# A change to a kernel

A Trainium2 kernel in raw Bass. Each change is traced through the code before it is run; then its result is given, and at the end why.

## The inputs

From the reference program:

~~~python
D_MODEL = 1024
BATCH = 1
SEQ = 512
DEPTH = 1
CHUNK = 64
N_MEM = 256
EPS = 1e-6
A_HEADS = 16
A_KV_HEADS = 2
A_HEAD_DIM = 64
A_GROUP = A_HEADS // A_KV_HEADS
WINDOW = 128
WIN_CHUNKS = WINDOW // CHUNK
KEY_SPAN = WIN_CHUNKS * CHUNK
REL_BUCKETS = 32
REL_MAX_DIST = WINDOW
X_HEADS = 4
X_HEAD_DIM = 128
POOL_WINDOWS = (2, 4, 8, 16)
POOL_GROUPS = len(POOL_WINDOWS)
POOL_GROUP_DIM = 128
POOL_WIDTH = POOL_GROUPS * POOL_GROUP_DIM
N_BRANCH = 3
D_FF = -(-8 * D_MODEL // 768) * 256
A_Q = A_HEADS * A_HEAD_DIM
A_KV = A_KV_HEADS * A_HEAD_DIM
X_Q = X_HEADS * X_HEAD_DIM
IN_COLS = A_Q + 2 * A_KV + X_Q + POOL_WIDTH + N_BRANCH * D_MODEL
kernel_name = "hybrid_swa_sink_pool_memxattn_block"
_drawn_inputs = setup_inputs
def setup_inputs(seed: int = 0) -> dict:
    key = jax.random.key(seed)
    ks = jax.random.split(key, 24)
    f32 = jnp.float32
    def nrm(k, shape, fan_in):
        return jax.random.normal(k, shape, f32) * (fan_in ** -0.5)
    def gain(k, shape):
        return jnp.ones(shape, f32) + 0.02 * jax.random.normal(k, shape, f32)
    L = DEPTH
    return {
        "x": jax.random.normal(ks[0], (BATCH, SEQ, D_MODEL), f32),
        "mem": jax.random.normal(ks[1], (BATCH, N_MEM, D_MODEL), f32),
        "norm_mix_pre": gain(ks[2], (L, D_MODEL)),
        "norm_mix_post": gain(ks[3], (L, D_MODEL)),
        "norm_mem": gain(ks[4], (L, D_MODEL)),
        "w_in": nrm(ks[5], (L, D_MODEL, IN_COLS), D_MODEL),
        "rel_bias": 0.1 * jax.random.normal(ks[6], (REL_BUCKETS, A_HEADS), f32),
        "attn_sinks": 0.5 * jax.random.normal(ks[7], (L, A_HEADS), f32),
        "w_mem_kv": nrm(ks[8], (L, D_MODEL, 2 * X_Q), D_MODEL),
        "w_pool_map": nrm(ks[9], (L, POOL_GROUPS, POOL_GROUP_DIM, POOL_GROUP_DIM), POOL_GROUP_DIM),
        "pool_scale": gain(ks[10], (L, POOL_WIDTH)),
        "w_branch_a": nrm(ks[11], (L, A_Q, D_MODEL), A_Q),
        "w_branch_x": nrm(ks[12], (L, X_Q, D_MODEL), X_Q),
        "w_branch_p": nrm(ks[13], (L, POOL_WIDTH, D_MODEL), POOL_WIDTH),
        "w_out": nrm(ks[14], (L, D_MODEL, D_MODEL), D_MODEL),
        "norm_ffn_pre": gain(ks[15], (L, D_MODEL)),
        "norm_ffn_post": gain(ks[16], (L, D_MODEL)),
        "w_ffn_gate": nrm(ks[17], (L, D_MODEL, D_FF), D_MODEL),
        "w_ffn_up": nrm(ks[18], (L, D_MODEL, D_FF), D_MODEL),
        "w_ffn_down": nrm(ks[19], (L, D_FF, D_MODEL), D_FF),
    }
def setup_inputs(seed=0):
    import zlib
    import numpy as np
    out = dict(_drawn_inputs(seed))
    spreads = {}
    factors = {'norm_mix_pre': 3.073,
     'norm_mix_post': 3.653,
     'norm_mem': 8.0,
     'rel_bias': 14.997,
     'attn_sinks': 64.0,
     'pool_scale': 9.841,
     'norm_ffn_pre': 3.447,
     'norm_ffn_post': 51.976}
    for name, (base, spread) in spreads.items():
        noise = np.random.default_rng([zlib.crc32(name.encode()), seed]).standard_normal(out[name].shape)
        drawn = base * np.exp(spread * noise) if base else spread * noise
        out[name] = __import__('jax').numpy.asarray(drawn.astype(out[name].dtype))
    for name, factor in factors.items():
        out[name] = (out[name] * factor).astype(out[name].dtype)
    return out
~~~

## The kernel

This version passes the check below. Parts that the changes do not touch are left out, as marked.

~~~python
import math
from contextlib import ExitStack
import numpy as np
import concourse.bass as bass
from concourse import mybir
F32 = mybir.dt.float32
F32R = mybir.dt.float32r
BF16 = mybir.dt.bfloat16
ALU = mybir.AluOpType
ACT = mybir.ActivationFunctionType
AX_X = mybir.AxisListType.X
P = 128
SEQ, D, N_MEM = 512, 1024, 256
TT, MT, KT = SEQ // P, N_MEM // P, D // P
CHUNK = 64
NC_ = SEQ // CHUNK
A_HEADS, HD, GROUPS = 16, 64, 2
KEYS = 2 * CHUNK
X_HEADS = 4
POOL_WINDOWS = (2, 4, 8, 16)
PAD = 16
# ... lines 22 to 29 left out
QX_COL = V_COL + P
PIN_COL = QX_COL + X_HEADS * P
GATE_COL = PIN_COL + 4 * P
A_UNITS = GROUPS * NC_
X_UNITS = X_HEADS * 2
# ... lines 35 to 41 stand in the diff
    rel = np.arange(-(KEYS - 1), CHUNK)[::-1]
    nb, n = REL_BUCKETS // 2, np.abs(rel)
    exact = nb // 2
    large = exact + (np.log(np.maximum(n, 1) / exact) / np.log(KEYS / exact) * (nb - exact)).astype(np.int32)
    ids = (rel > 0) * nb + np.where(n < exact, n, np.minimum(large, nb - 1))
    cuts = [0] + [i for i in range(1, len(ids)) if ids[i] != ids[i - 1]] + [len(ids)]
    return [(a, b, int(ids[a])) for a, b in zip(cuts, cuts[1:])]
def plan():
    steps = [[("mem", h)] for h in range(2 * X_HEADS)]
# ... lines 51 to 61 left out
    first = steps.index([("pin", 0)])
# ... lines 63 to 68 left out
    stream += [("out", k) for k in range(4, KT)]
# ... lines 70 to 72 left out
def encoder_block(nc, x, mem, g_mix_pre, g_mix_post, g_mem, w_in, rel_bias, sinks, w_mem_kv, w_pool_map,
                  pool_scale, w_branch_a, w_branch_x, w_branch_p, w_out, g_ffn_pre, g_ffn_post,
# ... lines 75 to 78 left out
    tile_no = {t: n for n, t in enumerate(tiles)}
    step_end = np.cumsum([len(s) for s in steps]).tolist()
    at_stream = {g: n for n, g in enumerate(stream)}
    UNIT0 = steps.index([("q", 5)])
    copied_kinds = ("mem", "k", "v", "q", "qx", "pin", "gate")
# ... lines 84 to 87 left out
    def ap(t, offset, pattern):
        return bass.AP(t.tensor, t.offset + offset, pattern)
    def row_bcast(v, n=D):
        return ap(v, 0, [[0, P], [1, n]])
    BASE = 16512
    def sb(name, kb, shape, dt=F32):
        return nc.alloc_sbuf_tensor_at(name, shape, dt, offset=BASE + int(kb * KB))
    raw = [sb(f"raw{i}", 8 * i, [P, 2, 1024]) for i in range(2)]
    narrow_at = [16, 24, 32, 196]
    w_hi = [sb(f"w_hi{i}", a, [P, 8, P], F32R) for i, a in enumerate(narrow_at)]
# ... lines 98 to 104 stand in the diff
    bias = sb("bias", 104.5, [P, GROUPS, 4, KEYS])
    mv = sb("mv", 108.5, [P, MT, X_HEADS, P])
    probs = [sb(f"probs{i}", 112.5 + 2 * i, [P, 4, P]) for i in range(2)]
    probsT = sb("probsT", 116.5, [P, 4, P])
    pooled = [sb(f"pooled{i}", 118.5 + 2.0625 * i, [P, PAD + SEQ]) for i in range(4)]
    vT = sb("vT", 118.5, [P, CHUNK + SEQ])
    mrg_hi, mrg_lo = sb("mrg_hi", 96, [P, KT, SEQ], F32R), sb("mrg_lo", 112, [P, KT, SEQ], F32R)
    oa_hi, oa_lo = sb("oa_hi", 128, [P, 8, SEQ], F32R), sb("oa_lo", 144, [P, 8, SEQ], F32R)
# ... lines 113 to 120 stand in the diff
    rel_row = sb("rel_row", 180, [A_HEADS, 192])
    bias_back = sb("bias_back", 184, [P, GROUPS, 4, KEYS])
    relT = sb("relT", 181, [A_HEADS, REL_BUCKETS])
    qx = sb("qx", 192, [P, X_HEADS, SEQ])
    mk = sb("mk", 200, [P, X_HEADS, N_MEM])
    mixed = [sb(f"mixed{i}", 192 + 2 * i, [P, SEQ]) for i in range(2)]
    part = sb("part", 200, [P, SEQ])
    out_at = [40, 48, 56, 64, 72, 80, 88, 196]
    wo_hi = [sb(f"wo_hi{k}", a, [P, D], F32R) for k, a in enumerate(out_at)]
    wo_lo = [sb(f"wo_lo{k}", a + 4, [P, D], F32R) for k, a in enumerate(out_at)]
# ... lines 131 to 139 stand in the diff
    down_at = [188, 16, 24, 32, 196, 148, 156, 164, 172]
    ND = len(down_at)
    wd_hi = [sb(f"wd_hi{k}", a, [P, D], F32R) for k, a in enumerate(down_at)]
    wd_lo = [sb(f"wd_lo{k}", a + 4, [P, D], F32R) for k, a in enumerate(down_at)]
# ... lines 144 to 155 stand in the diff
    minus_half, warm = small("minus_half", [P, 1]), small("warm", [P, 1])
    part_meansq = small("part_meansq", [P, 26])
    meansq = small("meansq", [P, 20])
    rstd = small("rstd", [P, 20])
    row_max = [small(f"row_max{i}", [P, 4]) for i in range(2)]
    neg_max = [small(f"neg_max{i}", [P, 4]) for i in range(2)]
    sink_gap = [small(f"sink_gap{i}", [P, 4]) for i in range(2)]
    row_sum = [small(f"row_sum{i}", [P, 4]) for i in range(2)]
    denom = [small(f"denom{i}", [P, 4]) for i in range(2)]
    inv_denom = [small(f"inv_denom{i}", [P, 4]) for i in range(2)]
    assert small_at[0] <= 207.8
    rel_dram = nc.dram_tensor("rel_scratch", [A_HEADS, 192], F32, kind="Internal").ap()
    NORM_MEM, NORM_X, NORM_MIX, NORM_POST = 0, MT, MT + TT, MT + 3 * TT
    norm_parts = [1] * NORM_MIX + [2, 1] * TT + [2] * TT
    norm_part = [sum(norm_parts[:n]) for n in range(len(norm_parts))]
    with ExitStack() as ctx:
        pair = [ctx.enter_context(nc.psum_tensor(f"pair{i}", [P, 2, SEQ], F32)) for i in range(4)]
        def bk(i):
            return pair[i // 2][:, i % 2, :]
        def row_banks(t):
            return pair[PAIR_OF[t]][:, :, :].rearrange("p a b -> p (a b)")
        def row_bank(t, h):
            return bk(2 * PAIR_OF[t] + h)
        scores = pair[2]
        def sem(name):
            return ctx.enter_context(nc.semaphore(name))
        raw_in = [sem(f"raw_in{i}") for i in range(2)]
        mem_loaded = [sem(f"mem_loaded{i}") for i in range(MT)]
        x_loaded = [sem(f"x_loaded{i}") for i in range(TT)]
        x_again = [sem(f"x_again{i}") for i in range(TT)]
        gain_loaded = {n: sem(f"gain_{n}") for n in ("mem", "pre", "post", "ffn_pre", "ffn_post")}
        rel_loaded, rel_built, rel_saved, bias_loaded = (sem(n) for n in ("rel_loaded", "rel_built", "rel_saved", "bias_loaded"))
# ... lines 188 to 196 stand in the diff
        o_full, o_hi_done, o_split = sem("o_full"), sem("o_hi_done"), sem("o_split")
        pool_diff_ready, map_hi_done = sem("pool_diff_ready"), sem("map_hi_done")
        sigmoid_ready, mixed_ready, mrg_hi_done, mrg_split = (sem(n) for n in ("sigmoid_ready", "mixed_ready", "mrg_hi_done", "mrg_split"))
        out_full, rows_gained, x1_ready = sem("out_full"), sem("rows_gained"), sem("x1_ready")
        ffn_full, silu_ready, prod_ready, f_hi_done, f_split = (sem(n) for n in ("ffn_full", "silu_ready", "prod_ready", "f_hi_done", "f_split"))
        down_used, down_full, result_ready, stored = (sem(n) for n in ("down_used", "down_full", "result_ready", "stored"))
# ... lines 203 to 207 left out
        def chunk_halves(first):
# ... lines 209 to 214 left out
            else:
# ... lines 216 to 218 left out
                if t == "mem":
                    v, col = w_mem_v, P * i
                elif t == "a":
                    v, col = wa_v, P * i
                elif t == "gate":
                    v, col = w_in_v, GATE_COL + D * (i % 6 // 2) + 2 * P * (i // 6)
# ... lines 225 to 241 left out
        def wait_split_free(eng, s):
# ... lines 243 to 245 left out
            elif kind == "out" and n < 4:
                eng.wait_ge(tile_full, tile_no[("gate", 23)] + 1)
            elif kind == "out":
                eng.wait_ge(tile_full, len(tiles))
                eng.wait_ge(mrg_split, KT)
            elif kind == "ffn" and n < 3:
                eng.wait_ge(tile_full, len(tiles))
            elif kind == "ffn" and n == 3:
                eng.wait_ge(out_full, TT)
            elif kind == "ffn":
                eng.wait_ge(ffn_full, n - 3)
            elif kind == "down" and n == 0:
                eng.wait_ge(rows_turned, E_V + 2 * TT)
            elif kind == "down" and n < 4:
                eng.wait_ge(ffn_full, 2 * FT - 4 + n)
            elif kind == "down" and n < ND:
                eng.wait_ge(ffn_full, 2 * FT)
            elif kind == "down":
                eng.wait_ge(down_used, n - ND + 1)
        def split_hi(eng, s):
# ... lines 266 to 268 left out
            eng.activation(split_at(s)[0], raw_view(s), ACT.Copy).then_inc(weights_hi, 1)
        def split_lo(eng, s):
            eng.wait_ge(weights_hi, s + 1)
            hi, lo = split_at(s)
            eng.tensor_tensor(lo, raw_view(s), hi.bitcast(F32), ALU.subtract).then_inc(weights_split, 1)
# ... lines 274 to 279 left out
        def o_at(u, hi):
            kind, a, b = unit_of(u)
            if kind == "a":
                return (oa_hi if hi else oa_lo)[:, 4 * a:4 * a + 4, CHUNK * b:CHUNK * b + CHUNK]
            return (ox_hi if hi else ox_lo)[:, a, 2 * P * b:2 * P * b + 2 * P]
# ... lines 285 to 293 stand in the diff
        E_MEM, E_X = 2 * MT, 2 * MT + 2 * TT
        E_MV, E_V = E_X + 2, E_X + 4
        block = ctx.enter_context(nc.Block())
        @block.sync
        def _(sp):
            chunks = len(stream) // 2
            def load_chunk(c):
                if c >= 2:
                    sp.wait_ge(weights_split, 2 * c - 2)
                for h, src in enumerate(chunk_halves(stream[2 * c])):
                    dst = raw[c % 2][:, h, :]
                    if len(src.shape) == 3:
                        dst = dst.rearrange("p (k n) -> p k n", k=4)
                    sp.dma_start(dst, src).then_inc(raw_in[c % 2], 16)
            for m in range(MT):
                sp.dma_start(mem_in[:, m, :], mem[P * m:P * m + P, :]).then_inc(mem_loaded[m], 16)
            load_chunk(0)
            load_chunk(1)
            for t in range(TT):
                sp.dma_start(x_in[:, t, :], x[P * t:P * t + P, :]).then_inc(x_loaded[t], 16)
            for half in range(2):
                sp.dma_start(sink[64 * half:64 * half + 64, :, :], ap(sinks, 8 * half, [[0, 64], [4, 2], [1, 4]]))\
                  .then_inc(smalls_loaded, 16)
            sp.dma_start(scale_p[:, :], pool_scale).then_inc(smalls_loaded, 16)
            for c in range(2, 6):
                load_chunk(c)
            sp.dma_start(w_map[:, :, :], w_pool_map.rearrange("g c d -> c g d")).then_inc(smalls_loaded, 16)
            sp.wait_ge(rel_built, 1)
            sp.dma_start(rel_dram, rel_row[:, :]).then_inc(rel_saved, 16)
            for i in range(4 * GROUPS):
                if i % 3 == 0:
                    load_chunk(6 + i // 3)
                if i == 0:
                    sp.wait_ge(rel_saved, 16)
                g, pr = divmod(i, 4)
                for half in range(2):
                    head = 8 * g + 4 * (pr % 2) + pr // 2 + 2 * half
                    sp.dma_start(bias_back[64 * half:64 * half + 64, g, pr, :],
                                 ap(rel_dram, 192 * head, [[1, CHUNK], [1, KEYS]])).then_inc(bias_loaded, 16)
            last_out = at_stream[("out", KT - 1)] // 2
            for c in range(9, chunks):
                load_chunk(c)
                if c == last_out:
                    sp.wait_ge(tile_full, len(tiles))
# ... lines 338 to 343 stand in the diff
            for t in range(TT):
                for h in range(2):
                    sp.wait_ge(result_ready, 2 * t + h + 1)
                    sp.dma_start(out[P * t:P * t + P, 512 * h:512 * h + 512], x1[:, t, 512 * h:512 * h + 512])\
                      .then_inc(stored, 16)
            sp.wait_ge(stored, 32 * TT)
# ... lines 350 to 355 stand in the diff
            pool.wait_ge(pool_chain, 1)
            pool.affine_select(out=ident[:, :], in_=ident[:, :], compare_op=ALU.not_equal, fill=1.0, base=0,
                               pattern=[[-1, P]], channel_multiplier=1).then_inc(consts_ready, 1)
            pool.memset(k_dup[:, :, 0:CHUNK], 0.0).then_inc(pads_ready, 1)
            pool.memset(vT[:, 0:CHUNK], 0.0).then_inc(pads_ready, 1)
            pool.wait_ge(consts_ready, PAD + 2)
# ... lines 362 to 366 left out
            def inverse_rms(n):
                c = norm_part[n]
                pool.wait_ge(squares_summed, c + 1)
                link(pool.tensor_scalar(meansq[:, n:n + 1], part_meansq[:, c:c + 1], 1.0, EPS, ALU.mult, ALU.add))
# ... lines 371 to 373 left out
                pool.tensor_tensor(rstd[:, n:n + 1], meansq[:, n:n + 1], minus_half[:, :], ALU.pow)\
                    .then_inc(rstd_ready, 1)
            for n in range(MT + TT):
                inverse_rms(n)
            pool.wait_ge(rows_turned, E_V)
            for i in range(4):
                pool.memset(pooled[i][:, 0:PAD], 0.0).then_inc(pads_ready, 1)
            pool.wait_ge(pads_ready, 6)
            for g, w in enumerate(POOL_WINDOWS):
                src = pooled[g % 2]
# ... lines 384 to 386 left out
                cur, d, n = src, 1, 0
                while d < w:
                    nxt = pooled[2 + n % 2]
                    link(pool.tensor_tensor(nxt[:, PAD:], cur[:, PAD:], cur[:, PAD - d:PAD + SEQ - d], ALU.add))
                    cur, d, n = nxt, 2 * d, n + 1
                diff = pooled[2 + n % 2]
                link(pool.tensor_scalar(diff[:, PAD:], cur[:, PAD:], 1.0 / w, 0.0, ALU.mult, ALU.add))
                link(pool.tensor_tensor(diff[:, PAD:PAD + w - 1], cur[:, PAD:PAD + w - 1], inv_count[:, 0:w - 1], ALU.mult))
                pool.tensor_tensor(diff[:, PAD:], diff[:, PAD:], src[:, PAD:], ALU.subtract).then_inc(pool_diff_ready, 1)
            for n in range(NORM_MIX, NORM_MIX + 3 * TT):
                inverse_rms(n)
        def diff_at(g):
# ... lines 399 to 406 stand in the diff
            def mean_square(src, n, scratch, h=0):
                c = norm_part[n] + h
                act.activation(scratch, src, ACT.Square, scale=1.0 / math.sqrt(D),
# ... lines 410 to 417 stand in the diff
                    act.wait_ge(o_full, u)
                act.activation(probsT[:, :, :], as4(bk(6)), ACT.Copy).then_inc(probsT_ready, 1)
            def exps(u):
                kind, a, b = unit_of(u)
# ... lines 422 to 428 left out
                else:
                    act.wait_ge(probs_turned, u - 1)
                    flat = pr[:, :, :].rearrange("p (t m) k -> p t (m k)", t=2)
                    for i in range(2):
                        ins = act.activation(flat[:, i, :], scores[:, i, 0:N_MEM], ACT.Exp,
# ... lines 434 to 436 left out
            def o_hi(u):
                act.wait_ge(o_full, u + 1)
                act.activation(o_at(u, True), o_psum(u), ACT.Copy).then_inc(o_hi_done, 1)
            def take(t):
                kind, i = t
                n = tile_no[t]
                src = bk(n % 4)
                act.wait_ge(tile_full, n + 1)
                if kind == "mem":
                    dst = mk[:, i, :] if i < X_HEADS else mvT[:, i - X_HEADS, :]
                    act.activation(dst, src[:, 0:N_MEM], ACT.Copy).then_inc(tile_copied, 1)
                elif kind == "k":
                    act.wait_ge(pads_ready, 2)
                    for g in range(GROUPS):
                        for half in range(2):
                            ins = act.activation(k_dup[64 * half:64 * half + 64, g, CHUNK:],
                                                 src[64 * g:64 * g + 64, :], ACT.Copy)
                    ins.then_inc(tile_copied, 1)
                elif kind == "v":
                    act.activation(vT[:, CHUNK:], src, ACT.Copy).then_inc(tile_copied, 1)
                elif kind == "q":
                    act.activation(q[:, i // 2, :, i % 2, :], src.rearrange("p (c t) -> p c t", c=NC_), ACT.Copy)\
                        .then_inc(tile_copied, 1)
                elif kind == "qx":
                    act.activation(qx[:, i, :], src, ACT.Copy).then_inc(tile_copied, 1)
                elif kind == "pin":
                    if i >= 2:
                        act.wait_ge(pool_diff_ready, i - 1)
                    act.wait_ge(rows_turned, E_V)
                    act.activation(pooled[i % 2][:, PAD:], src, ACT.Copy).then_inc(tile_copied, 1)
                elif kind == "gate":
                    if i >= 12:
                        act.wait_ge(mrg_split, 2 * (i // 6) - 2)
                    act.activation(gates[:, i % 12, :], src, ACT.Copy).then_inc(tile_copied, 1)
                elif kind == "map":
                    act.activation(op_hi[:, i, :], src, ACT.Copy, scale=scale_p[:, i:i + 1]).then_inc(map_hi_done, 1)
# ... lines 473 to 478 left out
            def merged_hi(j):
                act.wait_ge(mixed_ready, j + 1)
                act.activation(mrg_hi[:, j, :], mixed[j % 2][:, :], ACT.Copy).then_inc(mrg_hi_done, 1)
            for m in range(MT):
                act.wait_ge(mem_loaded[m], 16)
                mean_square(mem_in[:, m, :], NORM_MEM + m, square0[:, :])
            split_hi(act, 0)
            for e in range(E_MEM):
# ... lines 487 to 489 left out
            for s in range(NS):
                u = s - UNIT0
                if s < TT:
                    act.wait_ge(x_loaded[s], 16)
                    mean_square(x_in[:, s, :], NORM_X + s, square0[:, :])
# ... lines 495 to 507 left out
                if 1 <= s < 5:
                    for e in range(E_MEM + 2 * (s - 1), E_MEM + 2 * s):
                        turn_hi(e)
                if 0 <= u < UNITS:
                    exps(u)
                if steps[s][0][0] == "a":
                    sigmoids(steps[s][0][1])
            for j in (KT - 2, KT - 1):
# ... lines 516 to 524 stand in the diff
                done += 1
            for t in range(TT):
                if t >= 1:
                    h2_hi(t - 1)
                act.wait_ge(out_full, t + 1)
                for h in range(2):
                    mean_square(row_bank(t, h), NORM_MIX + 2 * t, square1[:, 0:512], h)
                act.wait_ge(x1_ready, t + 1)
                mean_square(x1[:, t, :], NORM_MIX + 2 * t + 1, square1[:, :])
# ... lines 534 to 538 left out
            h2_hi(TT - 1)
            for e in range(2 * FT):
# ... lines 541 to 544 left out
                if i < 2:
                    if f >= 1:
                        act.wait_ge(prod_ready, 2 * f - 1 + i)
                    act.activation(silu[i][:, :], bk(i), ACT.Silu).then_inc(silu_ready, 1)
                else:
                    n = 2 * f + i - 2
                    act.wait_ge(prod_ready, n + 1)
                    act.activation(f_hi[:, n, :], prod[i - 2][:, :], ACT.Copy).then_inc(f_hi_done, 1)
# ... lines 553 to 555 left out
            for t in range(TT):
                for h in range(2):
                    act.wait_ge(down_full, 2 * t + h + 1)
                    mean_square(row_bank(t, h), NORM_POST + t, square1[:, 0:512], h)
        @block.vector
        def _(dve):
            chain = [0]
            def link(ins):
# ... lines 564 to 583 stand in the diff
                dve.wait_ge(scores_full, u + 1)
                if kind == "a":
                    if u == 0:
                        dve.wait_ge(bias_loaded, 16 * 16)
                        v = bias_back[:, :, :, :]
# ... lines 589 to 593 left out
                    dve.scalar_tensor_tensor(out=pr[:, :, :].rearrange("p (a b) k -> p a b k", a=2),
# ... lines 595 to 597 left out
                                             op0=ALU.mult, op1=ALU.add).then_inc(scores_read, 1)
# ... lines 599 to 603 left out
                    dve.tensor_tensor(sink_gap[u % 2][:, :], sink[:, a, :], mx[:, :], ALU.subtract)
                    dve.tensor_scalar(neg_max[u % 2][:, :], mx[:, :], -1.0, None, ALU.mult).then_inc(neg_max_ready, 1)
                else:
                    link(dve.tensor_reduce(mx[:, 0:2], scores[:, :, 0:N_MEM], AX_X, ALU.max))
                    dve.tensor_scalar(neg_max[u % 2][:, 0:2], mx[:, 0:2], -X_SCALE, None, ALU.mult)\
                       .then_inc(neg_max_ready, 1)
            def normalise(u):
# ... lines 611 to 617 left out
                else:
                    link(dve.reciprocal(r[:, 0:2], row_sum[u % 2][:, 0:2]))
                    v, n, w = pr[:, :, :].rearrange("p (t m) k -> p t (m k)", t=2), 2, N_MEM
                dve.tensor_tensor(v, v, r[:, 0:n].unsqueeze(2).to_broadcast([P, n, w]), ALU.mult)\
                   .then_inc(probs_ready, 1)
            def o_lo(u):
                dve.wait_ge(o_hi_done, u + 1)
                dve.tensor_tensor(o_at(u, False), o_psum(u), o_at(u, True).bitcast(F32), ALU.subtract)\
                   .then_inc(o_split, 1)
            def map_lo(g):
                dve.wait_ge(map_hi_done, g + 1)
                dve.scalar_tensor_tensor(out=op_lo[:, g, :], in0=bk(tile_no[("map", g)] % 4), scalar=scale_p[:, g:g + 1],
                                         in1=op_hi[:, g, :].bitcast(F32), op0=ALU.mult, op1=ALU.subtract)\
                   .then_inc(tile_merged, 1)
            def merge(t):
                kind, j = t
                n = tile_no[t]
                b = "axp".index(kind)
# ... lines 636 to 640 left out
                dst = mixed[j % 2] if kind == "a" else part
                dve.tensor_tensor(dst[:, :], bk(n % 4), gate, ALU.mult).then_inc(tile_merged, 1)
                dve.wait_ge(tile_merged, merged_no[t])
                if kind != "a":
                    ins = dve.tensor_tensor(mixed[j % 2][:, :], mixed[j % 2][:, :], part[:, :], ALU.add)
                    if kind == "p":
                        link(ins)
                    else:
                        ins.then_inc(mixed_ready, 1)
            def merged_lo(j):
                dve.wait_ge(mrg_hi_done, j + 1)
# ... lines 652 to 668 stand in the diff
                if 0 <= u - 2 < UNITS:
                    o_lo(u - 2)
                if s >= 2 and steps[s - 2][0][0] == "p":
                    merged_lo(steps[s - 2][0][1])
                if 0 <= u < UNITS:
                    maxima(u)
                while done < stream_upto(s):
# ... lines 676 to 682 stand in the diff
                            map_lo(t[1])
# ... lines 684 to 691 stand in the diff
                    dve.wait_ge(rel_loaded, 16)
                    ranges = bucket_ranges()
                    for n, (a, b, bucket) in enumerate(ranges):
                        ins = dve.tensor_copy(rel_row[:, a:b], relT[:, bucket:bucket + 1].to_broadcast([A_HEADS, b - a]))
                        if n == len(ranges) - 1:
                            ins = dve.memset(rel_row[:, b:192], 0.0)
                    ins.then_inc(rel_built, 1)
                if s == 11:
                    for e in range(E_X, E_V):
                        dve.wait_ge(rows_turned, e + 1)
                        if e < E_MV:
                            dst = mv[:, e - E_X, :, :]
                        else:
                            dst = v_c[:, 4 * (e - E_MV):4 * (e - E_MV) + 4, :]
                        dve.tensor_copy(dst, as4(bk(4 + e % 4))).then_inc(turned_split, 1)
# ... lines 707 to 710 left out
            for j in (KT - 2, KT - 1):
                merged_lo(j)
            def gained(t, h, n, number):
                dve.wait_ge(squares_summed, norm_part[n] + h + 1)
                dve.tensor_tensor(y[t % 2][:, 512 * h:512 * h + 512], row_bank(t, h),
                                  g_post_b[:, 512 * h:512 * h + 512], ALU.mult).then_inc(rows_gained, 1)
                dve.wait_ge(rows_gained, number)
# ... lines 718 to 732 stand in the diff
                done += 1
            dve.wait_ge(gain_loaded["post"], 16)
# ... lines 735 to 757 stand in the diff
                dve.wait_ge(ffn_full, e + 1)
                if i >= 2:
                    n = 2 * f + i - 2
                    dve.wait_ge(silu_ready, n + 1)
                    dve.tensor_tensor(prod[i - 2][:, :], silu[i - 2][:, :], bk(i), ALU.mult).then_inc(prod_ready, 1)
                split_lo(dve, done)
                done += 1
                if i >= 2:
                    dve.wait_ge(f_hi_done, n + 1)
                    dve.tensor_tensor(f_lo[:, n, :], prod[i - 2][:, :], f_hi[:, n, :].bitcast(F32), ALU.subtract)\
# ... lines 768 to 772 left out
            dve.wait_ge(gain_loaded["ffn_post"], 16)
            for t in range(TT):
                if t >= 2:
                    dve.wait_ge(result_ready, 2 * t - 2)
                for h in range(2):
                    gained(t, h, NORM_POST + t, 2 * TT + 2 * t + h + 1)
# ... lines 779 to 782 left out
        def _(pe):
            def three(dst, whi, wlo, xhi, xlo, first, last, swap=False):
                pairs = [(whi, xhi), (whi, xlo), (wlo, xhi)]
                if swap:
                    pairs = [(xhi, whi), (xhi, wlo), (xlo, whi)]
# ... lines 788 to 802 stand in the diff
                dst = bk(n % 4)
                if n >= 4:
                    before = tiles[n - 4]
                    if before in copied_no:
                        pe.wait_ge(tile_copied, copied_no[before])
                    else:
                        pe.wait_ge(tile_merged, merged_no[before])
                if kind == "map":
                    pe.wait_ge(pool_diff_ready, i + 1)
                    pe.matmul(dst, w_map[:, i, :], diff_at(i)[:, PAD:], start=True, stop=True).then_inc(tile_full, 1)
# ... lines 813 to 815 left out
                if kind == "mem":
                    xhi, xlo, dst = memT_hi, memT_lo, dst[:, 0:N_MEM]
                elif kind in ("a", "p", "x"):
                    xhi, xlo = {"a": (oa_hi, oa_lo), "p": (op_hi, op_lo), "x": (ox_hi, ox_lo)}[kind]
                else:
                    xhi, xlo = hT_hi, hT_lo
                if kind == "mem" and i == 0:
                    pe.wait_ge(turned_split, E_MEM)
                if kind == "k":
                    pe.wait_ge(turned_split, E_X)
# ... lines 826 to 832 left out
                for k in ks:
                    kx = k - 4 if kind == "x" else k
                    ins = three(dst, whi[:, k, :], wlo[:, k, :], xhi[:, kx, :], xlo[:, kx, :],
# ... lines 836 to 839 left out
            def unit_scores(u):
# ... lines 841 to 843 left out
                else:
                    pe.wait_ge(turned_split, E_V)
                if kind == "a":
                    pe.wait_ge(tile_copied, copied_no[("q", 4 * a + 3)])
                    for pr in range(4):
                        lo = 64 * (pr // 2)
                        ins = pe.matmul(scores[:, pr // 2, KEYS * (pr % 2):KEYS * (pr % 2) + KEYS],
                                        q[lo:lo + 64, 2 * a + pr % 2, b, :, :].rearrange("p j t -> p (j t)"),
                                        k_dup[lo:lo + 64, a, CHUNK * b:CHUNK * b + KEYS], start=True, stop=True)
                else:
                    pe.wait_ge(tile_copied, copied_no[("qx", a)])
                    for i in range(2):
                        at = P * (2 * b + i)
                        ins = pe.matmul(scores[:, i, 0:N_MEM], qx[:, a, at:at + P], mk[:, a, :], start=True, stop=True)
                ins.then_inc(scores_full, 1)
            def unit_turn(u):
# ... lines 860 to 862 left out
                for i in range(4):
                    dst = i if u < A_UNITS else 2 * (i % 2) + i // 2
                    ins = pe.transpose(bk(6)[:, P * dst:P * dst + P], probs[u % 2][:, i, :], ident[:, :])
                ins.then_inc(probs_turned, 1)
            def unit_out(u):
# ... lines 868 to 871 left out
                if kind == "a":
                    for half in range(2):
                        ins = pe.matmul(bk(7)[64 * half:64 * half + 64, 0:2 * P], v_c[:, b, 64 * a:64 * a + 64],
                                        probsT[:, 2 * half:2 * half + 2, :], start=True, stop=True)
                else:
                    for m in range(MT):
# ... lines 878 to 889 stand in the diff
                    unit_scores(u)
                midway = (lambda: unit_turn(u - 1)) if 0 <= u - 1 < UNITS else None
                for t in steps[s]:
                    tile(t, s, midway)
# ... lines 894 to 896 left out
                if s < TT:
                    for h in range(2):
                        turn_rows(x_in[:, s, 512 * h:512 * h + 512], E_MEM + 2 * s + h)
                if s == 10:
                    pe.wait_ge(tile_copied, copied_no[("v", 0)])
                    for m in range(MT):
                        e = E_X + m
                        pe.wait_ge(turned_split, e - 3)
                        for h in range(X_HEADS):
                            ins = pe.transpose(bk(4 + e % 4)[:, P * h:P * h + P], mvT[:, h, P * m:P * m + P], ident[:, :])
                        ins.then_inc(rows_turned, 1)
                    for half in range(2):
                        e = E_MV + half
                        pe.wait_ge(turned_split, e - 3)
                        for i in range(4):
                            c = 4 * half + i
# ... lines 913 to 921 stand in the diff
                for k in range(KT):
                    if t == 0:
                        pe.wait_ge(weights_split, at_stream[("out", k)] + 1)
                        pe.wait_ge(mrg_split, k + 1)
                    for h in range(2):
                        ins = three(row_bank(t, h), wo_hi[k][:, 512 * h:512 * h + 512], wo_lo[k][:, 512 * h:512 * h + 512],
                                    mrg_hi[:, k, P * t:P * t + P], mrg_lo[:, k, P * t:P * t + P],
                                    k == 0, k == KT - 1, swap=True)
# ... lines 930 to 932 left out
            def ffn_part(e, lo, hi):
                for k in range(KT):
                    ins = three(bk(e % 4)[:, lo:hi], w_hi[e % 4][:, k, :], w_lo[e % 4][:, k, :],
                                h2T_hi[:, k, lo:hi], h2T_lo[:, k, lo:hi], k == 0, k == KT - 1)
                return ins
            for e in range(EARLY):
                if e == EARLY - 1:
                    turn_h2(TT - 1)
                pe.wait_ge(weights_split, at_stream[("ffn", e)] + 1)
                pe.wait_ge(turned_split, E_V + 6)
                ffn_part(e, 0, 3 * P)
            pe.wait_ge(turned_split, E_V + 8)
            for e in range(EARLY):
                ffn_part(e, 3 * P, SEQ).then_inc(ffn_full, 1)
            for e in range(EARLY, 2 * FT):
# ... lines 948 to 951 left out
                ffn_part(e, 0, SEQ).then_inc(ffn_full, 1)
            def down(t, k, halves=(0, 1)):
                s = k % ND
                for h in halves:
                    ins = three(row_bank(t, h), wd_hi[s][:, 512 * h:512 * h + 512], wd_lo[s][:, 512 * h:512 * h + 512],
# ... lines 957 to 959 left out
            pe.wait_ge(turned_split, E_V + 8)
# ... lines 961 to 969 left out
            for t in range(TT):
# ... lines 971 to 977 left out
_INS = ["x", "mem", "norm_mix_pre", "norm_mix_post", "norm_mem", "w_in", "rel_bias", "attn_sinks", "w_mem_kv",
        "w_pool_map", "pool_scale", "w_branch_a", "w_branch_x", "w_branch_p", "w_out", "norm_ffn_pre",
        "norm_ffn_post", "w_ffn_gate", "w_ffn_up", "w_ffn_down"]
def kernel(**inputs):
# ... lines 982 to 984 left out
    arrays, args = {}, []
    for name in _INS:
        a = np.ascontiguousarray(inputs[name])
        if name != "rel_bias":
# ... lines 989 to 996 stand in the diff
        arrays[f"in_{name}"] = a
        args.append(nc.dram_tensor(f"in_{name}", a.shape, mybir.dt.from_np(a.dtype), kind="ExternalInput").ap())
    result = nc.dram_tensor("result", (SEQ, D), F32, kind="ExternalOutput").ap()
    encoder_block(nc, *args, result)
    r = run_bass_kernel_spmd(nc, [arrays], core_ids=[0])
    return r.results[0]["result"].reshape(1, SEQ, D)
~~~

## The check

Each version is built for the chip and then run in the instruction-level simulator with its race detector on. The run must end, and the outputs must be finite and agree with the reference within bounds. A version can fail by a data race, a semaphore race, a deadlock, NaN or inf, wrong values, a read of memory that it has not written, or a refusal by the build. The simulator fills memory that was never written with NaN and refuses most reads of bytes that still belong to an earlier tile.

## Change 1, to the kernel above

~~~diff
--- before.py
+++ after.py
@@ -35,7 +35,7 @@
 UNITS = A_UNITS + X_UNITS
 KB = 1024
 PAIR_OF = (2, 0, 1, 3)
-WARM_UP = 30
+WARM_UP = (8, 4, 4, 12)
 EARLY = 3
 TAIL = 8
 def bucket_ranges():
@@ -98,7 +98,6 @@
     w_lo = [sb(f"w_lo{i}", a + 4, [P, 8, P], F32R) for i, a in enumerate(narrow_at)]
     hT_hi, hT_lo = sb("hT_hi", 40, [P, KT, SEQ], F32R), sb("hT_lo", 56, [P, KT, SEQ], F32R)
     memT_hi, memT_lo = sb("memT_hi", 72, [P, KT, N_MEM], F32R), sb("memT_lo", 80, [P, KT, N_MEM], F32R)
-    hT, memT = sb("hT", 56, [P, KT, SEQ]), sb("memT", 80, [P, KT, N_MEM])
     gates = sb("gates", 72, [P, 12, SEQ])
     k_dup = sb("k_dup", 96, [P, GROUPS, CHUNK + SEQ])
     v_c = sb("v_c", 100.5, [P, NC_, P])
@@ -113,8 +112,9 @@
     x_in = sb("x_in", 128, [P, TT, D])
     mem_in = sb("mem_in", 144, [P, MT, D])
     square0 = sb("square0", 152, [P, D])
+    g_mem_b = sb("g_mem_b", 156, [P, D])
     q = sb("q", 160, [P, 4, NC_, 2, CHUNK])
-    diag_in = sb("diag_in", 173, [P, MT + TT, P])
+    g_mix_pre_b = sb("g_mix_pre_b", 172, [P, D])
     ox_hi, ox_lo = sb("ox_hi", 160, [P, 4, SEQ], F32R), sb("ox_lo", 168, [P, 4, SEQ], F32R)
     op_hi, op_lo = sb("op_hi", 176, [P, 4, SEQ], F32R), sb("op_lo", 184, [P, 4, SEQ], F32R)
     mvT = sb("mvT", 176, [P, X_HEADS, N_MEM])
@@ -131,9 +131,8 @@
     x1 = sb("x1", 128, [P, TT, D])
     g_post_b = sb("g_post_b", 144, [P, D])
     h2T_hi, h2T_lo = sb("h2T_hi", 148, [P, KT, SEQ], F32R), sb("h2T_lo", 164, [P, KT, SEQ], F32R)
-    h2T = sb("h2T", 164, [P, KT, SEQ])
     y = [sb(f"y{i}", 180 + 4 * i, [P, D]) for i in range(2)]
-    diag_h2 = sb("diag_h2", 188, [P, TT, P])
+    g_ffn_pre_b = sb("g_ffn_pre_b", 188, [P, D])
     f_hi, f_lo = sb("f_hi", 40, [P, FT, SEQ], F32R), sb("f_lo", 84, [P, FT, SEQ], F32R)
     silu = [sb(f"silu{i}", 180 + 2 * i, [P, SEQ]) for i in range(2)]
     prod = [sb(f"prod{i}", 184 + 2 * i, [P, SEQ]) for i in range(2)]
@@ -144,12 +143,13 @@
     w_map = sb("w_map", 204, [P, 4, P])
     square1 = sb("square1", 204, [P, D], BF16)
     ident = sb("ident", 206, [P, P])
+    gain_row = [sb(f"gain_row{i}", 188 + 4 * i, [1, D]) for i in range(2)]
+    ones_row = sb("ones_row", 196, [1, P])
     small_at = [206.5]
     def small(name, shape):
         t = sb(name, small_at[0], shape)
         small_at[0] += 32 * math.ceil(4 * int(np.prod(shape[1:])) / 32) / KB
         return t
-    gain_cols = {n: small(f"gain_{n}", [P, KT]) for n in ("mem", "pre", "ffn_pre")}
     sink = small("sink", [P, GROUPS, 4])
     scale_p = small("scale_p", [P, 4])
     inv_count = small("inv_count", [P, PAD])
@@ -188,9 +188,10 @@
         smalls_loaded = sem("smalls_loaded")
         consts_ready, pads_ready, warmed = sem("consts_ready"), sem("pads_ready"), sem("warmed")
         pool_chain, vec_chain = sem("pool_chain"), sem("vec_chain")
+        ones_ready, gain_spread, gain_copied = sem("ones_ready"), sem("gain_spread"), sem("gain_copied")
         weights_hi, weights_split = sem("weights_hi"), sem("weights_split")
         squares_summed, rstd_ready = sem("squares_summed"), sem("rstd_ready")
-        diag_ready, rows_turned, turned_scaled, turned_hi, turned_split = (sem(n) for n in ("diag_ready", "rows_turned", "turned_scaled", "turned_hi", "turned_split"))
+        rows_normed, rows_turned, turned_hi, turned_split = (sem(n) for n in ("rows_normed", "rows_turned", "turned_hi", "turned_split"))
         tile_full, tile_copied, tile_merged = sem("tile_full"), sem("tile_copied"), sem("tile_merged")
         scores_full, scores_read, neg_max_ready, exps_done = (sem(n) for n in ("scores_full", "scores_read", "neg_max_ready", "exps_done"))
         probs_ready, probs_turned, probsT_ready = (sem(n) for n in ("probs_ready", "probs_turned", "probsT_ready"))
@@ -285,9 +286,9 @@
         def o_psum(u):
             v = bk(7)[:, 0:2 * P]
             return v.rearrange("p (j q) -> p j q", j=4) if u < A_UNITS else v
-        def turned_at(e, part):
+        def turned_at(e, hi):
             t, h = (e // 2, e % 2) if e < 2 * MT else (e // 2 - MT, e % 2)
-            dst = ((memT_hi, memT_lo, memT) if e < 2 * MT else (hT_hi, hT_lo, hT))[("hi", "lo", "all").index(part)]
+            dst = ((memT_hi, memT_lo) if e < 2 * MT else (hT_hi, hT_lo))[0 if hi else 1]
             return dst[:, 4 * h:4 * h + 4, P * t:P * t + P]
         def as4(v):
             return v.rearrange("p (j q) -> p j q", j=4)
@@ -338,6 +339,7 @@
                     for t in range(TT):
                         sp.dma_start(x1[:, t, :], x[P * t:P * t + P, :]).then_inc(x_again[t], 16)
                     sp.dma_start(g_post_b[:, :], row_bcast(g_mix_post)).then_inc(gain_loaded["post"], 16)
+                    sp.dma_start(g_ffn_pre_b[:, :], row_bcast(g_ffn_pre)).then_inc(gain_loaded["ffn_pre"], 16)
                 if c == at_stream[("ffn", 20)] // 2:
                     sp.wait_ge(x1_ready, TT)
                     sp.dma_start(g_post_b[:, :], row_bcast(g_ffn_post)).then_inc(gain_loaded["ffn_post"], 16)
@@ -350,6 +352,7 @@
         @block.gpsimd
         def _(pool):
             pool.memset(ident[:, :], 0.0).then_inc(pool_chain, 1)
+            pool.memset(ones_row[:, :], 1.0).then_inc(ones_ready, 1)
             pool.memset(minus_half[:, :], -0.5).then_inc(consts_ready, 1)
             for i in range(PAD):
                 pool.memset(inv_count[:, i:i + 1], 1.0 / (i + 1)).then_inc(consts_ready, 1)
@@ -399,8 +402,8 @@
             return pooled[2 + (g + 1) % 2]
         @block.scalar
         def _(act):
-            for name, g in (("mem", g_mem), ("pre", g_mix_pre), ("ffn_pre", g_ffn_pre)):
-                act.dma_start(gain_cols[name][:, :], g).then_inc(gain_loaded[name], 16)
+            for i, (name, g) in enumerate((("mem", g_mem), ("pre", g_mix_pre))):
+                act.dma_start(gain_row[i][:, :], ap(g, 0, [[D, 1], [1, D]])).then_inc(gain_loaded[name], 16)
             act.dma_start(relT[:, :], rel_bias).then_inc(rel_loaded, 16)
             act.wait_ge(consts_ready, 1)
             act.activation(warm[:, :], minus_half[:, :], ACT.Square).then_inc(warmed, 1)
@@ -410,8 +413,8 @@
                                accum_out=part_meansq[:, c:c + 1]).then_inc(squares_summed, 1)
                 act.wait_ge(squares_summed, c + 1)
             def turn_hi(e):
-                act.wait_ge(turned_scaled, e + 1)
-                act.activation(turned_at(e, "hi"), turned_at(e, "all"), ACT.Copy).then_inc(turned_hi, 1)
+                act.wait_ge(rows_turned, e + 1)
+                act.activation(turned_at(e, True), as4(bk(4 + e % 4)), ACT.Copy).then_inc(turned_hi, 1)
             def probsT_copy(u):
                 act.wait_ge(probs_turned, u + 1)
                 if u >= 1:
@@ -516,9 +519,9 @@
                 merged_hi(j)
             def h2_hi(t):
                 for h in range(2):
-                    act.wait_ge(turned_scaled, E_X + 2 * t + h + 1)
-                    dst = (slice(None), slice(4 * h, 4 * h + 4), slice(P * t, P * t + P))
-                    act.activation(h2T_hi[dst], h2T[dst], ACT.Copy).then_inc(turned_hi, 1)
+                    act.wait_ge(rows_turned, E_V + 2 * t + h + 1)
+                    act.activation(h2T_hi[:, 4 * h:4 * h + 4, P * t:P * t + P], as4(row_bank(t, h)), ACT.Copy)\
+                        .then_inc(turned_hi, 1)
             n_out = at_stream[("ffn", 0)]
             while done < n_out:
                 split_hi(act, done)
@@ -564,20 +567,18 @@
                 chain[0] += 1
                 ins.then_inc(vec_chain, 1)
                 dve.wait_ge(vec_chain, chain[0])
-            def make_diag(dst, n):
+            def copy_gain(i, dst):
+                dve.wait_ge(gain_spread, i + 1)
+                dve.tensor_copy(dst, pair[i][:, :, :].rearrange("p a b -> p (a b)")).then_inc(gain_copied, 1)
+                dve.wait_ge(gain_copied, i + 1)
+            def norm_rows(dst, src, n, gain):
                 dve.wait_ge(rstd_ready, n + 1)
-                dve.tensor_scalar(dst, ident[:, :], rstd[:, n:n + 1], None, ALU.mult).then_inc(diag_ready, 1)
-            def turned_gain(dst, src, h, name):
-                dve.tensor_tensor(dst, as4(src),
-                                  gain_cols[name][:, 4 * h:4 * h + 4].unsqueeze(2).to_broadcast([P, 4, P]),
-                                  ALU.mult).then_inc(turned_scaled, 1)
-            def turn_scale(e):
-                dve.wait_ge(rows_turned, e + 1)
-                turned_gain(turned_at(e, "all"), bk(4 + e % 4), e % 2, "mem" if e < E_MEM else "pre")
+                dve.scalar_tensor_tensor(out=dst, in0=src, scalar=rstd[:, n:n + 1], in1=gain, op0=ALU.mult,
+                                         op1=ALU.mult).then_inc(rows_normed, 1)
             def turn_lo(e):
                 dve.wait_ge(turned_hi, e + 1)
-                dve.tensor_tensor(turned_at(e, "lo"), turned_at(e, "all"), turned_at(e, "hi").bitcast(F32), ALU.subtract)\
-                   .then_inc(turned_split, 1)
+                dve.tensor_tensor(turned_at(e, False), as4(bk(4 + e % 4)), turned_at(e, True).bitcast(F32),
+                                  ALU.subtract).then_inc(turned_split, 1)
             def maxima(u):
                 kind, a, b = unit_of(u)
                 pr, mx = probs[u % 2], row_max[u % 2]
@@ -652,17 +653,14 @@
                 dve.tensor_tensor(mrg_lo[:, j, :], mixed[j % 2][:, :], mrg_hi[:, j, :].bitcast(F32), ALU.subtract)\
                    .then_inc(mrg_split, 1)
                 dve.wait_ge(mrg_split, j + 1)
-            dve.wait_ge(consts_ready, PAD + 2)
+            copy_gain(0, g_mem_b[:, :])
+            copy_gain(1, g_mix_pre_b[:, :])
             for m in range(MT):
-                make_diag(diag_in[:, m, :], NORM_MEM + m)
-            dve.wait_ge(gain_loaded["mem"], 16)
-            for e in range(E_MEM):
-                turn_scale(e)
+                norm_rows(mem_in[:, m, :], mem_in[:, m, :], NORM_MEM + m, g_mem_b[:, :])
             split_lo(dve, 0)
             for e in range(E_MEM):
                 turn_lo(e)
             split_lo(dve, 1)
-            dve.wait_ge(gain_loaded["pre"], 16)
             done = 2
             for s in range(NS):
                 u = s - UNIT0
@@ -676,7 +674,7 @@
                     split_lo(dve, done)
                     done += 1
                 if s < TT:
-                    make_diag(diag_in[:, MT + s, :], NORM_X + s)
+                    norm_rows(x_in[:, s, :], x_in[:, s, :], NORM_X + s, g_mix_pre_b[:, :])
                 if s >= 1:
                     for t in steps[s - 1]:
                         if t[0] == "map":
@@ -684,8 +682,6 @@
                         elif t[0] in "axp":
                             merge(t)
                 if 1 <= s < 5:
-                    for e in range(E_MEM + 2 * (s - 1), E_MEM + 2 * s):
-                        turn_scale(e)
                     for e in range(E_MEM + 2 * (s - 1), E_MEM + 2 * s):
                         turn_lo(e)
                 if s == TT + 1:
@@ -718,15 +714,11 @@
             def add_rows(t, n, lo, hi):
                 return dve.scalar_tensor_tensor(out=x1[:, t, lo:hi], in0=y[t % 2][:, lo:hi], scalar=rstd[:, n:n + 1],
                                                 in1=x1[:, t, lo:hi], op0=ALU.mult, op1=ALU.add)
-            def h2_scale(t):
-                for h in range(2):
-                    dve.wait_ge(rows_turned, E_V + 2 * t + h + 1)
-                    turned_gain(h2T[:, 4 * h:4 * h + 4, P * t:P * t + P], row_bank(t, h), h, "ffn_pre")
             def h2_lo(t):
                 for h in range(2):
                     dve.wait_ge(turned_hi, E_X + 2 * t + h + 1)
                     dst = (slice(None), slice(4 * h, 4 * h + 4), slice(P * t, P * t + P))
-                    dve.tensor_tensor(h2T_lo[dst], h2T[dst], h2T_hi[dst].bitcast(F32), ALU.subtract)\
+                    dve.tensor_tensor(h2T_lo[dst], as4(row_bank(t, h)), h2T_hi[dst].bitcast(F32), ALU.subtract)\
                        .then_inc(turned_split, 1)
             while done < at_stream[("ffn", 0)]:
                 split_lo(dve, done)
@@ -735,23 +727,20 @@
             dve.wait_ge(gain_loaded["ffn_pre"], 16)
             for t in range(TT):
                 if t >= 1:
-                    h2_scale(t - 1)
                     h2_lo(t - 1)
                 dve.wait_ge(x_again[t], 16)
                 if t >= 2:
-                    dve.wait_ge(x1_ready, t - 1)
+                    dve.wait_ge(rows_turned, E_V + 2 * t - 2)
                 for h in range(2):
                     gained(t, h, NORM_MIX + 2 * t, 2 * t + h + 1)
                 dve.wait_ge(rstd_ready, NORM_MIX + 2 * t + 1)
                 add_rows(t, NORM_MIX + 2 * t, 0, D).then_inc(x1_ready, 1)
-                n = NORM_MIX + 2 * t + 1
                 if t < 3:
                     split_lo(dve, done)
                     done += 1
-                make_diag(diag_h2[:, t, :], n)
+                norm_rows(y[t % 2][:, :], x1[:, t, :], NORM_MIX + 2 * t + 1, g_ffn_pre_b[:, :])
             split_lo(dve, done)
             done += 1
-            h2_scale(TT - 1)
             h2_lo(TT - 1)
             for e in range(2 * FT):
                 f, i = divmod(e, 4)
@@ -788,15 +777,15 @@
                 for n, (a, b) in enumerate(pairs):
                     ins = pe.matmul(dst, a, b, start=first and n == 0, stop=last and n == 2)
                 return ins
-            def turn_by(dst, src, diag):
+            def turn_to(dst, src):
                 for i in range(4):
-                    ins = pe.matmul(dst[:, P * i:P * i + P], src[:, P * i:P * i + P], diag, start=True, stop=True)
+                    ins = pe.transpose(dst[:, P * i:P * i + P], src[:, P * i:P * i + P], ident[:, :])
                 ins.then_inc(rows_turned, 1)
             def turn_rows(src, e):
-                pe.wait_ge(diag_ready, e // 2 + 1)
+                pe.wait_ge(rows_normed, e // 2 + 1)
                 if E_MEM <= e:
-                    pe.wait_ge(turned_scaled, e - 3)
-                turn_by(bk(4 + e % 4), src, diag_in[:, e // 2, :])
+                    pe.wait_ge(turned_split, e - 3)
+                turn_to(bk(4 + e % 4), src)
             def tile(t, s, midway=None):
                 kind, i = t
                 n = tile_no[t]
@@ -878,12 +867,23 @@
                         ins = pe.matmul(bk(7)[:, 0:2 * P], mv[:, m, a, :], probsT[:, 2 * m:2 * m + 2, :],
                                         start=(m == 0), stop=(m == MT - 1))
                 ins.then_inc(o_full, 1)
+            def warm_up(n):
+                for _ in range(n):
+                    pe.transpose(bk(3)[:, 0:P], ident[:, :], ident[:, :])
             pe.wait_ge(consts_ready, PAD + 2)
-            for _ in range(WARM_UP):
-                pe.transpose(bk(7)[:, 0:P], ident[:, :], ident[:, :])
+            pe.wait_ge(ones_ready, 1)
+            warm_up(WARM_UP[0])
+            for i, name in enumerate(("mem", "pre")):
+                pe.wait_ge(gain_loaded[name], 16)
+                for h in range(2):
+                    ins = pe.matmul(bk(2 * i + h), ones_row[:, :], gain_row[i][:, 512 * h:512 * h + 512],
+                                    start=True, stop=True)
+                ins.then_inc(gain_spread, 1)
             for m in range(MT):
+                warm_up(WARM_UP[1 + m])
                 for h in range(2):
                     turn_rows(mem_in[:, m, 512 * h:512 * h + 512], 2 * m + h)
+            warm_up(WARM_UP[1 + MT])
             for s in range(NS):
                 u = s - UNIT0
                 if 0 <= u < UNITS:
@@ -913,9 +913,9 @@
                             ins = pe.transpose(bk(4 + e % 4)[:, P * i:P * i + P], vT[:, CHUNK * c:CHUNK * c + P], ident[:, :])
                         ins.then_inc(rows_turned, 1)
             def turn_h2(t):
-                pe.wait_ge(diag_ready, MT + TT + t + 1)
-                for h in range(2):
-                    turn_by(row_bank(t, h), x1[:, t, 512 * h:512 * h + 512], diag_h2[:, t, :])
+                pe.wait_ge(rows_normed, MT + TT + t + 1)
+                for h in range(2):
+                    turn_to(row_bank(t, h), y[t % 2][:, 512 * h:512 * h + 512])
             for t in range(TT):
                 if t == 1:
                     pe.wait_ge(tile_merged, merged_no[tiles[-1]])
@@ -989,8 +989,8 @@
             a = a[0]
         if name == "rel_bias":
             a = a.T
-        elif name in ("pool_scale", "norm_mem", "norm_mix_pre", "norm_ffn_pre"):
-            a = a.reshape(-1, P).T
+        elif name == "pool_scale":
+            a = a.reshape(4, P).T
         elif name == "attn_sinks":
             a = a.reshape(GROUPS, 2, 2, 2).transpose(2, 0, 3, 1)
         a = np.ascontiguousarray(a)
~~~

### Trace

1. The diff, hunk by hunk.
- `WARM_UP` goes from 30 to the tuple `(8, 4, 4, 12)`.
- `hT`, `memT`, `diag_in`, `h2T`, `diag_h2` and `gain_cols` are removed. `g_mem_b` (156), `g_mix_pre_b` (172), `g_ffn_pre_b` (188), `gain_row` (188 and 192) and `ones_row` (196) are added.
- Semaphores `ones_ready`, `gain_spread`, `gain_copied` and `rows_normed` are added; `diag_ready` and `turned_scaled` go.
- `turned_at` takes a flag instead of a part name.
- Sync loads `g_ffn_pre_b`; Pool fills `ones_row`; Scalar's queue loads two gain rows.
- `turn_hi`, `turn_lo`, `h2_hi` and `h2_lo` read PSUM directly.
- Vector gets `copy_gain` and `norm_rows`, and loses the diagonal and scaling steps.
- PE turns rows by transpose, broadcasts gains by matmul into `bk(2 * i + h)`, and warms up in `bk(3)` instead of `bk(7)`.
- `turn_h2` reads `y`; the host keeps norm gains as flat rows.

2. New buffers in bytes. `g_mem_b` covers 156 to 160 KB, directly after `square0` (152 to 156). `g_mix_pre_b` covers 172 to 176, the last quarter of `q`, that is `q[:, 3]` for q tiles 6 and 7. Are q tiles written before the gain's last read? The `k` tile waits on `turned_split >= E_X` = 12, which needs all `turn_lo` calls, which need all four x `norm_rows`. The q tiles follow it on PE. Closed.

3. `gain_row` covers 188 to 196 and `ones_row` 196 to 196.5. `qx` (192 to 200) and `op_lo` (184 to 192) are filled much later, behind tiles that PE issues after the gain matmuls have been consumed through `gain_spread`. Pool writes `ones_row` with `ones_ready`, and PE has `pe.wait_ge(ones_ready, 1)`. The gain rows are loaded with +16 each and awaited by name. The source `[[D, 1], [1, D]]` matches the `[1, D]` destination. Closed.

4. Legality of the broadcast matmul. The stationary operand is `ones_row` [1, 128] and the moving operand is `gain_row` [1, 512], both fp32 from partition 0, with output [128, 512], exactly one bank. `start=True, stop=True` makes each its own group. By the Trainium skill's PSUM page one output may fill one bank, so this is legal.

5. Banks around startup. PE issues in this order:
- `warm_up(8)`: eight transposes into `bk(3)[:, 0:P]`.
- i=0: matmuls into `bk(0)`, `bk(1)`; `gain_spread` = 1.
- i=1: matmuls into `bk(2)`, `bk(3)`; `gain_spread` = 2.
- m=0: `warm_up(WARM_UP[1])`, four transposes into `bk(3)[:, 0:P]`.
- m=0: `turn_rows`, with its first wait `pe.wait_ge(rows_normed, 1)`.

Vector meanwhile does `copy_gain(0, ...)`: wait `gain_spread >= 1`, then read banks 0 and 1. Then `copy_gain(1, ...)`: wait `gain_spread >= 2`, then read all of `pair[1]`, banks 2 and 3, into `g_mix_pre_b`.

6. Does anything hold the four m=0 transposes until `copy_gain(1)` has read bank 3? The copy's completion is `gain_copied`, and the only wait on it is Vector's own `dve.wait_ge(gain_copied, i + 1)`. PE's next wait after the i=1 matmuls is inside `turn_rows`, which comes after `warm_up` in the loop body. The body of `warm_up` is only `pe.transpose(bk(3)[:, 0:P], ident[:, :], ident[:, :])`, with no wait. So nothing orders the write against Vector's read of the same bank and quadrants; even the bytes overlap, columns 0 to 127 of bank 3. The suspicion stands.

7. Consequence. The matmul's increment releases Vector while PE continues straight into the transposes. The Trainium skill's PSUM page says that a TensorE write against a VectorE read of one bank and quadrant is an error, and hardware does not arbitrate. If the transposes land first, `g_mix_pre_b[:, 512:640]` receives identity rows instead of gains. Either way the accesses are unordered.

8. The other warm-ups. Before m=1, PE has passed `rows_normed >= 1`, and Vector's first `norm_rows` follows both gain copies, which it awaited; so that `warm_up(4)` is ordered. The final twelve precede tile 3's own write to `bk(3)` on the same engine, also ordered. Tile 0 writes `bk(0)` only after `turned_split >= 4`, well after the copies. Only the m=0 warm-up is exposed.

9. Row turning counts. `rows_normed` goes to 1 and 2 for mem, then 3 to 6 for x; PE waits on `e // 2 + 1`, so e=0 needs 1, e=4 needs 3 and e=11 needs 6. Bank `4 + e % 4` is read by Scalar, then by Vector, since `turn_lo` waits on `turned_hi >= e + 1`. PE reuses it at e=4 with `turned_split >= 1`, at e=8 with 5, and at e=11 with 8. The in-place rewrite of `x_in` comes after `rstd_ready`, hence after Scalar's square read. No fault.

10. Progress at startup: at s=0 PE needs `rows_normed` 3, which Vector supplies in its s=0 trip after `turn_lo(0..3)`. At s=2 the wait for `turned_split >= 5` is met by Vector's s=1 trip. No cycle appears in the printed lines; Scalar's pre-loop lines 487 to 489 are left out.

11. The h2 phase. `norm_rows(y[t % 2], x1[:, t])` follows `add_rows`' read of the same `y` on Vector, with `rstd_ready` for the new norm implying `x1_ready`. Reuse at t=2 waits on `rows_turned >= E_V + 2` and at t=3 on `E_V + 4`, the two halves of t-2 each time. `turn_h2(t)` overwrites `row_bank(t, h)` after `rows_normed`, which follows `gained` and both squares. `h2_lo` reads that bank after `turned_hi`, and early ffn banks 0 to 2 wait for `turned_split >= E_V + 6`. Closed.

12. `g_ffn_pre_b` at 188 to 192 is loaded after `tile_full >= len(tiles)`, so `op_lo` is no longer read. `wd_hi[0]` at 188 waits on `rows_turned >= E_V + 2 * TT`, after the last `norm_rows`. The load is awaited through `gain_loaded["ffn_pre"]`. Closed.

13. Ranking. One fault was found, and it is met at startup on every schedule: the m=0 warm-up transposes write `bk(3)` with no wait while `copy_gain(1)` reads it. Wrong gains could follow, but the race detector should see the unordered PE write and Vector read first. The forecast is a data race on PSUM bank 3.

Verdict before the run: it fails with a data race (chance of passing: 4 in 100).

### Result

The version failed with a data race.

~~~text
PsumBankConflict: PSUM bank conflict (core 0): DVE READ(pair1) and the earlier PE WRITE(pair1) both use PSUM bank 3, partitions 0-31, and nothing orders them: the earlier instruction is PE instruction #16 and engine DVE is only synchronized with PE instructions through #12.
Prior Instruction I-2832 :  PE Matmult out=[dt.float32@pair1_set+512:[[1024, 128], [1, 128]]] in=[dt.float32@ident_148_set:[[128, 128], [1, 128]], dt.float32@ident_148_set:[[128, 128], [1, 128]]] start_tensor_calc=True stop_tensor_calc=True is_transpose=True tile_size=(128, 128) tile_position=(0, 0) 
Current Instruction I-1664 : DVE TensorCopy wait:S[gain_spread]>=2 out=[dt.float32@g_mix_pre_b_85_set:[[1024, 128], [1, 1024]]] in=[dt.float32@pair1_set:[[1024, 128], [1, 1024]]]  update:S[gain_copied]++1
~~~

## Trying a fix

Steps 5 to 7 found this. PE #16 is the last m=0 transpose into `bk(3)`; `gain_spread>=2` orders the DVE copy of `pair1` behind PE only through #12. PE needs `gain_copied` at 2 before `warm_up(WARM_UP[1])`. A move to `bk(7)` would let the last warm-up overwrite e=3.

~~~diff
--- before.py
+++ after.py
@@ -880,4 +880,5 @@
                                     start=True, stop=True)
                 ins.then_inc(gain_spread, 1)
+            pe.wait_ge(gain_copied, 2)
             for m in range(MT):
                 warm_up(WARM_UP[1 + m])
~~~

Both copies complete before PE issues another write to banks 0 to 3, so the bank 3 conflict closes for every later warm-up and tile. The copies need only `gain_spread`, which PE signals before the new wait, so no cycle arises; two increments are all that `gain_copied` gets. The remaining risk is a fault hidden behind startup, such as an overlap with buffers whose waits stand in left-out lines, and the checks in steps 9 to 12 make that unlikely. Chance of passing: 88 in 100.

The patched version passed the check.

The run confirms that waiting for `gain_copied` at 2 clears the reported conflict, and that no other fault stops this version in the simulator; the patched version was not run on a chip. The patch cures the fault. It gives up the overlap of the m=0 warm-up with the gain copies. By the printed code that overlap could be kept by sending the two warm-ups inside the loop to `bk(7)` and leaving the last one in `bk(3)`.

## Why change 1 failed

The deciding rule is in the message: two engines use one PSUM bank and "nothing orders them". Before the change the warm-ups wrote `bk(7)`, where no gain result waited to be read.

A run on a chip could go wrong as well: the Trainium skill's PSUM page says a TensorE write at the same time as a VectorE read of one bank and quadrant raises an error and mostly gives wrong reads.

The trace in hindsight. The trace's forecast was right, and step 6 decided it.

Step 8's claim that only the m=0 warm-up is exposed agrees with the code and holds.

Step 2 leans on left-out lines of `plan()` for the `k` tile preceding the q tiles. Step 3 does not mention `w_hi[3]`, also at 196, whose split order is left out. The patched version keeps these placements, so its pass settles both doubts for the simulator, as well as the progress doubt of step 10.

To carry over. When PE writes again, with real work or with a warm-up, into a PSUM bank and quadrant whose result another engine copies out, check that a wait, direct or through other semaphores, orders that write after the copy's completion. The semaphore that announced the result orders only the copy after PE's earlier writes.
